# A change to a kernel

A Trainium2 kernel in raw Bass. Each change is traced through the code before it is run; then its result is given, and at the end why.

## The inputs

From the reference program:

~~~python
D_MODEL = 1024
BATCH = 1
SEQ = 512
DEPTH = 1
DEC_BATCH = 8
DEC_SEQ = 1
PAST_LEN = 4096
PAGE_SIZE = 128
PLE_DIM = 256
A_WIDTH = D_MODEL
A_GROUPS = 8
A_GROUP_DIM = A_WIDTH // A_GROUPS
A_CHUNK = 128
GLA_HEADS = 4
GLA_DK = D_MODEL // 2 // GLA_HEADS
GLA_DV = D_MODEL // GLA_HEADS
GLA_RANK = 16
GLA_TAU = 16.0
GLA_CHUNK = 16
PEER_HEADS = 8
PEER_NKEYS = 128
PEER_N = PEER_NKEYS * PEER_NKEYS
PEER_DKEY = 256
PEER_TOPK = 16
PEER_BLOCK = 128
DEEPNORM_ALPHA = (2.0 * DEPTH) ** 0.25
DEEPNORM_BETA = (8.0 * DEPTH) ** -0.25
LN_EPS = 1e-5
IN_SIZES = (A_WIDTH, A_WIDTH, GLA_HEADS * GLA_DK, GLA_HEADS * GLA_DK, GLA_HEADS * GLA_DV, GLA_HEADS * GLA_DV, GLA_RANK, D_MODEL, D_MODEL)
IN_COLS = sum(IN_SIZES)
kernel_name = 'hybrid_gmlp_gla_peer_decoder_step'
_drawn_inputs = setup_inputs
def setup_inputs(seed: int = 0) -> dict:
    key = jax.random.key(seed)
    ks = jax.random.split(key, 32)
    def nrm(k, shape, scale):
        return jax.random.normal(k, shape, jnp.float32) * scale
    return {
        'x_prompt': nrm(ks[0], (BATCH, SEQ, D_MODEL), 1.0),
        'x_sample': nrm(ks[1], (DEC_BATCH, DEC_SEQ, D_MODEL), 1.0),
        'state_gla': nrm(ks[2], (DEPTH, DEC_BATCH, GLA_HEADS, GLA_DK, GLA_DV), 0.5),
        'p_prompt': nrm(ks[3], (DEPTH, BATCH, SEQ, PLE_DIM), 1.0),
        'p_sample': nrm(ks[4], (DEPTH, DEC_BATCH, DEC_SEQ, PLE_DIM), 1.0),
        'w_in': nrm(ks[5], (DEPTH, D_MODEL, IN_COLS), D_MODEL ** -0.5),
        'w_s': nrm(ks[6], (DEPTH, A_GROUPS, A_CHUNK, A_CHUNK), A_CHUNK ** -0.5),
        'b_s': 1.0 + nrm(ks[7], (DEPTH, A_GROUPS, A_CHUNK), 0.1),
        'ln_v_g': 1.0 + nrm(ks[8], (DEPTH, A_WIDTH), 0.05),
        'ln_v_b': nrm(ks[9], (DEPTH, A_WIDTH), 0.02),
        'w_gk': nrm(ks[10], (DEPTH, GLA_RANK, GLA_HEADS * GLA_DK), GLA_RANK ** -0.5),
        'b_gk': nrm(ks[11], (DEPTH, GLA_HEADS * GLA_DK), 0.1),
        'gla_norm_g': 1.0 + nrm(ks[12], (DEPTH, GLA_DV), 0.05),
        'w_br_a': nrm(ks[13], (DEPTH, A_WIDTH, D_MODEL), A_WIDTH ** -0.5),
        'w_br_b': nrm(ks[14], (DEPTH, GLA_HEADS * GLA_DV, D_MODEL), (GLA_HEADS * GLA_DV) ** -0.5),
        'w_o': nrm(ks[15], (DEPTH, D_MODEL, D_MODEL), DEEPNORM_BETA * D_MODEL ** -0.5),
        'ln1_g': 1.0 + nrm(ks[16], (DEPTH, D_MODEL), 0.05),
        'ln1_b': nrm(ks[17], (DEPTH, D_MODEL), 0.02),
        'peer_wq': nrm(ks[18], (DEPTH, D_MODEL, PEER_HEADS * PEER_DKEY), D_MODEL ** -0.5),
        'peer_keys': nrm(ks[19], (DEPTH, PEER_HEADS, 2, PEER_NKEYS, PEER_DKEY // 2), (PEER_DKEY // 2) ** -0.5),
        'peer_u': nrm(ks[20], (DEPTH, PEER_N, D_MODEL), D_MODEL ** -0.5),
        'peer_v': nrm(ks[21], (DEPTH, PEER_N, D_MODEL), DEEPNORM_BETA),
        'ln2_g': 1.0 + nrm(ks[22], (DEPTH, D_MODEL), 0.05),
        'ln2_b': nrm(ks[23], (DEPTH, D_MODEL), 0.02),
        'w_pe': nrm(ks[24], (DEPTH, PLE_DIM, D_MODEL), PLE_DIM ** -0.5),
        'w_pg': nrm(ks[25], (DEPTH, D_MODEL, D_MODEL), D_MODEL ** -0.5),
    }
def setup_inputs(seed=0):
    import zlib
    import numpy as np
    out = dict(_drawn_inputs(seed))
    spreads = {}
    factors = {'ln_v_b': 2.857, 'ln2_b': 3.224}
    for name, (base, spread) in spreads.items():
        noise = np.random.default_rng([zlib.crc32(name.encode()), seed]).standard_normal(out[name].shape)
        drawn = base * np.exp(spread * noise) if base else spread * noise
        out[name] = __import__('jax').numpy.asarray(drawn.astype(out[name].dtype))
    for name, factor in factors.items():
        out[name] = (out[name] * factor).astype(out[name].dtype)
    return out
~~~

## The kernel

This version passes the check below. Parts that the changes do not touch are left out, as marked.

~~~python
import math
from contextlib import ExitStack
import concourse.bass as bass
from concourse import mybir
F32 = mybir.dt.float32
U32 = mybir.dt.uint32
ALU = mybir.AluOpType
ACT = mybir.ActivationFunctionType
AX = mybir.AxisListType
D = 1024
T, S = 512, 8
N = T + S
NT = T // 128
KC = D // 128
G = 8
H, DK, DV, RANK = 4, 128, 256, 16
PH, NK, TOPK = 8, 128, 16
SLOTS = PH * TOPK
# ... lines 19 to 22 left out
BC = 256
BLOCKS = [f"{name}{i}" for name, width in (("q", H * DK), ("k", H * DK), ("v", D), ("va", D), ("ua", D), ("r", D),
                                           ("ga", D), ("gb", D), ("bra", D), ("brb", D)) for i in range(width // BC)]
TILES = ((0, 1), (2, 3, NT))
NG = (256, 256 + S)
CW = 256 + S
# ... lines 29 to 37 stand in the diff
def group(j):
    return 0 if j < 2 else 1
def rows(j):
    return 128 if j < NT else S
def cols(j):
    return slice(128 * j, 128 * j + rows(j))
# ... lines 44 to 49 left out
def weave(a, b):
    out, done = [], 0
    for i, e in enumerate(a):
        out.append(e)
# ... lines 54 to 57 left out
def mixers(g):
# ... lines 59 to 83 left out
    vln = [("vln", j, part) for j in TILES[g] for part in range(2)]
    out += weave(ua, vln)
    out += weave(columns(g, "ga"), [("job", g, "z", half, j) for j in TILES[g] for half in range(2)])
    out += columns(g, "bra")
# ... lines 88 to 90 left out
def queries(g):
    return [("job", g, "wq", i, j) for i in range(PH) for j in TILES[g]]
def cost(e):
    if e[0] == "job":
        return {"low": 1.5, "decay": 1.0, "wo": 3.8, "wq": 3.8, "att": 1.2, "o": 1.6, "kv": 1.0, "ot": 1.0, "z": 2.0,
                "outer": 1.4, "os": 3.2, "sk": 1.0, "t1": 1.0, "t2": 1.0}.get(e[2], 3.6)
    return 1.0
def spread_over(events, first, last):
    table, total, run = {}, sum(cost(e) for e in events), 0.0
    start = first[0] * TOPK + first[1]
    n = last[0] * TOPK + last[1] - start + 1
    for e in events:
        at = start + min(int(run / total * n), n - 1)
        table.setdefault(divmod(at, TOPK), []).append(e)
# ... lines 105 to 108 left out
def rest(j):
    return turn(1, "t2", j) + [("job", 1, w, s, j) for s in range(4) for w in ("pg", "pe")]
def choice(j, h):
    parts = [("route", j, h, part) for part in range(ROUTE_PARTS)]
    return parts[:2] + [("q turn", j, h), ("scores", j, h)] + parts[2:]
def choices_at():
    table = {}
    def put(events, step, slots):
        for e, k in zip(events, slots):
            table.setdefault(divmod(TOPK * step + k, TOPK), []).append(e)
    for r in range(1, ITERS):
        if r == 1:
            put(choice(0, 1), -1, (1, 2, 2, 3, 4, 5, 6, 7, 8))
        elif r - 3 in range(SAMPLE_ROUTES_AT - 1, SAMPLE_ROUTES_AT + 2):
            put(choice(*divmod(r, PH)), r - 3, (8, 9, 10, 11, 12, 13, 14, 15, 15))
        elif r == 2 * PH:
            put(choice(*divmod(r, PH)), r - 3, (7, 9, 10, 11, 13, 15, 16, 18, 20))
        else:
            put(choice(*divmod(r, PH)), r - 3, (5, 7, 8, 10, 12, 14, 16, 18, 20))
# ... lines 128 to 131 left out
def plan():
    x1 = [[("x1", j, part) for part in range(2)] for j in range(NT + 1)]
    wo, wq = out_rows(0), queries(0)
    out = mixers(0) + wo[:7] + x1[0][:1] + wo[7:] + x1[0][1:] + turn(0, "t1", 0) + wq[:1]
    out += choice(0, 0)
    out += x1[1] + turn(0, "t1", 1) + wq[1:2]
    second = out_rows(1) + [e for j in TILES[1] for e in x1[j]]
# ... lines 139 to 142 left out
    for j, at in REST_AT.items():
        for k, e in enumerate(rest(j)):
            behind.setdefault((at, k + 2), []).append(e)
    choices = choices_at()
    for n in range(-1, ITERS + 1):
        for k in range(TOPK):
            if n == SAMPLE_DOTS_AT and k % 2 == 0:
# ... lines 150 to 163 stand in the diff
                    out.append(("spread", n // 2))
            if n >= 1 and k % 4 == 3:
                out.append(("sums", n - 1, k - 3))
            b = (TOPK * (n - SAMPLE_DOTS_AT) + k + 1) // 2
            if k % 2 and b in range(S):
                out += [("job", 1, "row", b, s) for s in range(2)]
            out += choices.get((n, k), [])
# ... lines 171 to 177 stand in the diff
ON_DVE = ("kv", "ot", "outer", "brb", "z", "bra", "wo", "pe", "row", "ssum")
ACT_DONE = {e: n + 1 for n, e in enumerate(e for e in JOB if e[2] not in ON_DVE)}
DVE_DONE = {e: n + 1 for n, e in enumerate(e for e in JOB if e[2] in ON_DVE)}
JOB_AT = list(JOB)
BANKS = 3
FIRST = 32 - S
def stream_of(g):
    order = [(name, 2 if name in ("q", "k") else 4) for name in ("q", "k", "v", "r", "gb", "brb", "va", "ua", "ga", "bra")]
    out = [(g, name, i) for name, n in order for i in ((2, 3, 0, 1) if name == "gb" else range(n))]
    out += [(g, "wo", i, half) for i in range(2) for half in range(2)]
    return out + [(g, "wq", i, half) for i in range(PH // 2) for half in range(2)]
STREAM = stream_of(0) + stream_of(1)
AT = {b: s for s, b in enumerate(STREAM)}
def last_job(b):
    return max(n for e, n in JOB.items() if e[1:3] == b[:2] and e[3] // (2 if b[1] in ("wo", "wq") else 1) == b[2])
def numbers(keys):
    return {k: n for n, k in enumerate(keys)}
ROUTE = numbers(e[1:3] for e in PLAN if e[0] == "route" and e[3] == 0)
LN = numbers(e[:2] for e in PLAN if e[0] in ("vln", "x1", "x2") and e[2] == 0)
X2 = numbers(e[1] for e in PLAN if e[0] == "x2" and e[2] == 0)
REST = numbers(e[4] for e in PLAN if e[0] == "job" and e[2:4] == ("pe", 3))
PT_IN = {j: sum(16 if i == NT else 128 for i in list(REST)[:REST[j] + 1]) for j in REST}
U_SAMPLE, V_SAMPLE = (SAMPLE_DOTS_AT + 1) * TOPK, (SAMPLE_SUMS_AT - 1) * TOPK
def u_number(n, k):
    before = k // 2 + 1 if n == SAMPLE_DOTS_AT + 1 else S if n > SAMPLE_DOTS_AT else 0
    return n * TOPK + k + before
def u_sample(b):
    return U_SAMPLE + 3 * b
def v_number(n, k):
    before = 4 * (1 + k // 8) if n == SAMPLE_SUMS_AT - 1 else S if n >= SAMPLE_SUMS_AT else 0
# ... lines 208 to 213 stand in the diff
                 w_o, ln1_g, ln1_b, w_q, keys_t, u_tab, v_tab, ln2_g, ln2_b, w_pe, w_pg,
                 y_all, st_p, st_s, cv_p, cv_s):
    with ExitStack() as ctx:
        def sem(name):
            return ctx.enter_context(nc.semaphore(name))
        def tensor(name, shape, dt=F32):
            return ctx.enter_context(nc.sbuf_tensor(name, shape, dt))
# ... lines 221 to 225 left out
        def at(off, *shape, dtype=F32):
            n = math.prod(shape)
            assert off + n <= WORDS, (off, n)
            placed.append(off)
            t = nc.alloc_sbuf_tensor_at(f"at{off}_{len(placed)}", [128, *shape], dtype, offset=base + 4 * off)
            return t[(slice(None),) * (1 + len(shape))]
        place = [0]
        def room(n):
            place[0] += n
            return place[0] - n
        def take(*shape):
            return at(room(math.prod(shape)), *shape)
        TW = KC * CW
        O_RING = room(RING * 2048)
        ring = [at(O_RING + 2048 * i, KC, BC) for i in range(RING)]
        ring_wide = [at(O_RING + 2048 * i, KC // 2, 512) for i in range(RING)]
        keysT = take(2 * PH, NK)
        O_X1 = room((NT + 1) * D)
# ... lines 244 to 251 stand in the diff
        gl = take(KC, RANK)
        bsrow = take(G * 128)[0:1]
        ubuf = [take(D) for _ in range(UB)]
        vbuf = [take(D) for _ in range(VB)]
        wpadV = [take(PAIR, 32) for _ in range(2)]
        Q = [take(PH, 256) for _ in range(2)]
        onehot = take(2, TOPK, TOPK)
        scores = onehot.rearrange("p a b c -> p (a b c)")[:, 0:2 * NK].rearrange("p (a b) -> p a b", a=2)
        cand = onehot.rearrange("p a b c -> p (a b c)")[:, 2 * NK:2 * NK + TOPK * TOPK]
        qT = take(2, 128)
        O_X, O_QK, O_R = room(TW), room(TW), room(TW)
        xT, qkT, rT = (at(o, KC, CW) for o in (O_X, O_QK, O_R))
        gbT, x1T, uaT = qkT, qkT, rT
        O_L = room(2592)
        logT, gaT = at(O_L, H, CW), at(O_L, KC, CW)
        Ep, Em = at(O_L + H * CW, H, 128), at(O_L + H * CW + 512, H, 128)
        o_at = O_L + H * CW
        oN = [at(o_at, H, DV), at(O_X1 + 2 * D, H, DV)]
        attS, knat = at(o_at + 1024, 2, 128), at(o_at + 1280, 2, 128)
        knatS = at(o_at + 1024, H, 128)[0:S]
        kpad = at(O_L, S, 128)[0:S]
        S0 = at(O_X1 + 2 * D, S, DV)
        mask, ones = take(128), take(128)
        aP = take(128)
        assert place[0] == WORDS, place[0]
        wpg = [at(O_RING, KC, 512), at(O_QK, KC, 512)]
        sg, pT = at(O_RING + 4096, D), at(O_RING + 5120, 2, 128)
        wpe = at(O_X, 2, D)
        x2T = at(O_L, KC, 128)
        idxS, gatesS = at(O_L + 1024, 2, TOPK, dtype=U32), at(O_L + 1056, 2, TOPK)
# ... lines 282 to 287 stand in the diff
        def q_of(j, h):
            return Q[j % 2][:, h, :] if j < NT else qS[:, h, :]
        ident = tensor("ident", [128, 128])
        idx = tensor("idx", [128, AHEAD, TOPK], U32)
        gates = tensor("gates", [128, AHEAD, TOPK])
        wgt, wT = tensor("wgt", [128, 2, PAIR]), tensor("wT", [128, 2, PAIR])
        idxV = [tensor(f"idxV{i}", [128, PAIR], U32) for i in range(4)]
        vals, e12 = (tensor(n, [128, 2, TOPK]) for n in ("vals", "e12"))
        abf = vals
        inds, abu = (tensor(n, [128, 2, TOPK], U32) for n in ("inds", "abu"))
        indf = tensor("indf", [128, 2, TOPK])
        top, ex, iota16 = (tensor(n, [128, TOPK]) for n in ("top", "ex", "iota16"))
        topi = tensor("topi", [128, TOPK], U32)
        iotau = tensor("iotau", [128, TOPK], U32)
        hraw, hact = (tensor(n, [128, 2, TOPK]) for n in ("hraw", "hact"))
# ... lines 303 to 315 left out
        Y = ctx.enter_context(nc.psum_tensor("Y", [128, 2, 512], F32))
        PJ = ctx.enter_context(nc.psum_tensor("PJ", [128, BANKS, 512], F32))
        R = ctx.enter_context(nc.psum_tensor("R", [128, 512], F32))
        XD = ctx.enter_context(nc.psum_tensor("XD", [128, 1024], F32))
        x_in = [sem(f"x_in{i}") for i in range(KC // 2)]
        x2_in, gl_in, small_in, row_in, ws_in = (sem(n) for n in ("x2_in", "gl_in", "small_in", "row_in", "ws_in"))
        blk_in = [sem(f"blk_in{i}") for i in range(RING)]
        lnv_in, ln1_in, ln2_in, keys_in = (sem(n) for n in ("lnv_in", "ln1_in", "ln2_in", "keys_in"))
        xr_in = [sem(f"xr_in{j}") for j in range(NT + 1)]
        wpg_in, wpe_in, pt_in = sem("wpg_in"), sem("wpe_in"), sem("pt_in")
        s0_in, s0_out = sem("s0_in"), sem("s0_out")
        const_ok, cst_v, pool_chain, act_chain, dve_chain = (sem(n) for n in (
            "const_ok", "cst_v", "pool_chain", "act_chain", "dve_chain"))
        pj_done, pj_act, pj_dve = sem("pj_done"), sem("pj_act"), sem("pj_dve")
        soft_part, mid_ok, fac_ok, ent_ok, e_ok, qk_ok = (sem(n) for n in (
            "soft_part", "mid_ok", "fac_ok", "ent_ok", "e_ok", "qk_ok"))
        att_ok, s_ok, ms_ok, sdo_ok, on_ok, kpad_ok, s0_new = (sem(n) for n in (
            "att_ok", "s_ok", "ms_ok", "sdo_ok", "on_ok", "kpad_ok", "s0_new"))
# ... lines 334 to 341 stand in the diff
        x3_ok, cv_out, stp_out, y_out = (sem(n) for n in ("x3_ok", "cv_out", "stp_out", "y_out"))
        block = ctx.enter_context(nc.Block())
        @block.sync
        def _(sp):
            def load_block(s):
                b = STREAM[s]
                if s >= RING:
                    sp.wait_ge(pj_done, last_job(STREAM[s - RING]) + 1)
# ... lines 350 to 355 left out
            def load_v_norm():
                sp.dma_start(lna_g, lnv_g.partition_broadcast(128)).then_inc(lnv_in, 16)
                sp.dma_start(lna_b, lnv_b.partition_broadcast(128)).then_inc(lnv_in, 16)
# ... lines 359 to 375 left out
                load_block(s)
            sp.dma_start(wsT, ws_t).then_inc(ws_in, 16)
            sp.dma_start(w00[:, :], ws0.partition_broadcast(S)).then_inc(row_in, 16)
            sp.dma_start(gng[:, :], gn_g).then_inc(row_in, 16)
            sp.dma_start(bsrow, b_s).then_inc(row_in, 16)
            load_v_norm()
# ... lines 382 to 389 stand in the diff
            rest_order = list(REST)
            for e in PLAN:
                if e[0] == "job":
                    for s in both.get(JOB[e], []):
                        if s + RING < len(STREAM):
                            load_block(s + RING)
                    if e == ("job", 0, "ga", 3, 1):
# ... lines 397 to 402 stand in the diff
                        sp.dma_start(wpe, w_pe).then_inc(wpe_in, 16)
                        load_p(rest_order[0])
                    if e[2:] == ("z", 1, NT):
                        sp.wait_ge(pj_done, JOB[e] + 1)
                        sp.wait_ge(cv_out, 32)
                        for j in TILES[1]:
                            sp.dma_start(x1[0:rows(j), j, :], x_all[cols(j), :]).then_inc(xr_in[j], 16)
                    if e[2:] == ("kv", 1, NT - 1):
                        sp.wait_ge(s_ok, 2 * NT)
                        sp.dma_start(st_p, Sst).then_inc(stp_out, 16)
                    if e[2] == "sk":
                        sp.wait_ge(pj_done, JOB["job", 1, "ot", 1, NT - 1] + 1)
                        sp.dma_start(S0, state[0]).then_inc(s0_in, 16)
                    if e[2] == "os":
                        h = e[3]
                        sp.wait_ge(s0_new, S * (h + 1))
                        sp.wait_ge(pj_done, JOB[e] + 1)
# ... lines 420 to 423 left out
                    if e[2:4] == ("pe", 3):
                        j = e[4]
                        i = REST[j]
                        if i + 1 < len(rest_order):
                            sp.wait_ge(pj_done, JOB[e] + 1)
                            load_p(rest_order[i + 1])
                        sp.wait_ge(x3_ok, 4 * (i + 1))
                        if j == NT:
                            sp.dma_start(y_all[cols(j), :], x1[0:S, j, :]).then_inc(y_out, 16)
                        else:
                            natural_order = y_all[cols(j), :].rearrange("(j c i) d -> c j i d", j=4, c=4)
                            for c in range(4):
                                sp.dma_start(natural_order[c], x1[32 * c:32 * c + 32, j, :]).then_inc(y_out, 16)
                elif e[0] == "vln" and e[2] == 1:
# ... lines 438 to 441 left out
                    if j in (1, NT):
                        sp.wait_ge(vn_ok, j + 1)
                        sp.dma_start(lna_g, ln1_g.partition_broadcast(128)).then_inc(ln1_in, 16)
                        sp.dma_start(lna_b, ln1_b.partition_broadcast(128)).then_inc(ln1_in, 16)
                elif e == ("x1", 1, 1):
                    sp.wait_ge(x1_ok, 2)
                    load_v_norm()
            sp.wait_ge(stp_out, 16)
# ... lines 450 to 453 left out
        def _(pool):
# ... lines 455 to 458 left out
            pool.iota(iotau[:, :], pattern=[[1, TOPK]], base=0, channel_multiplier=0).then_inc(pool_chain, 1)
            pool.wait_ge(pool_chain, 3)
            pool.tensor_copy(iota16[:, :], iotau[:, :]).then_inc(const_ok, 1)
            pool.affine_select(out=ident[:, :], in_=ident[:, :], compare_op=ALU.not_equal, fill=1.0, base=0,
                               pattern=[[-1, 128]], channel_multiplier=1).then_inc(const_ok, 1)
# ... lines 464 to 478 stand in the diff
                if n == SAMPLE_DOTS_AT:
# ... lines 480 to 485 stand in the diff
                    if n == SAMPLE_SUMS_AT and k % 8 == 0:
                        for b in range(k // 2, k // 2 + 4):
                            gather_v(v_sample(b), idxT[:, FIRST + b:FIRST + b + 1])
                    if n + 1 < ITERS:
                        gather_u(u_number(n + 1, k), idx[:, (n + 1) % AHEAD, k:k + 1])
                    if n >= 1:
                        g = tokens_of((n - 1) % 2 * TOPK + k)
                        gather_v(v_number(n - 1, k), idxV[(n - 1) // 2 % 4][:, g:g + 1])
        @block.scalar
        def _(act):
# ... lines 496 to 500 left out
            def evacuate(e):
                _, g, name, i, c = e if len(e) == 5 else (*e, None)
                ng = NG[g]
                src = PJ[:, JOB[e] % BANKS, :]
                act.wait_ge(pj_done, JOB[e] + 1)
# ... lines 506 to 530 left out
                elif name == "wq":
                    p = rows(c)
                    if c == NT:
                        act.wait_ge(x1_ok, NT + 1)
                        b = slice(i % 4 * 32, i % 4 * 32 + 32)
                        act.activation(qS[b, i // 4, :], src[b, 0:256], ACT.Copy).then_inc(pj_act, 1)
                        return
                    if g:
                        act.wait_ge(qt_done, ROUTE[c - 2, PH - 1] + 1)
# ... lines 540 to 581 left out
            def head_outputs(j, first, n, p, src):
                for i in range(n):
                    last = act.activation(oN[j % 2][0:p, first + i, :], src[0:p, i * DV:(i + 1) * DV], ACT.Square,
                                          accum_out=ss[0:p, j % 2, first + i:first + i + 1])
                link(last)
                act.activation(oN[j % 2][0:p, first:first + n, :], src[0:p, 0:n * DV].rearrange("p (a b) -> p a b", a=n),
                               ACT.Copy).then_inc(pj_act, 1)
            def route(j, h, part):
                r, q = ROUTE[j, h], q_of(j, h)
                if part == 0:
                    act.wait_ge(varr_ok, r + 1)
                    act.activation(sdR[:, :], mvR[:, :, 1:2].rearrange("p a b -> p (a b)"), ACT.Sqrt).then_inc(sdr_ok, 1)
                elif part == 1:
# ... lines 595 to 599 left out
                elif part == 5:
# ... lines 601 to 613 left out
            def spread(m):
                act.wait_ge(w_ok, m + 1)
                if m >= 2:
                    act.wait_ge(v_used, v_number(2 * m - 3, TOPK - 1) + 1)
# ... lines 618 to 625 left out
            for e in PLAN:
                what, args = e[0], e[1:]
                if what == "job":
                    if e in ACT_DONE:
                        evacuate(e)
                elif what == "soft":
                    soft_logs(*args)
                elif what == "decays":
                    decays(*args)
                elif what == "rms":
                    j = args[0]
# ... lines 637 to 639 left out
                elif what in ("vln", "x1", "x2") and args[1] == 0:
                    p, i = rows(args[0]), int(what == "x2")
                    act.wait_ge(var_ok, LN[what, args[0]] + 1)
                    act.activation(sd[i][0:p, :], mv[i][0:p, 1:2], ACT.Sqrt).then_inc(sd_ok, 1)
                elif what == "route":
                    route(*args)
                elif what == "q turn":
                    turned(*args)
                elif what == "scores":
                    take_scores(*args)
                elif what == "gelu":
                    n = args[0]
                    act.wait_ge(h_ok, n + 1)
                    act.activation(hact[:, n % 2, :], hraw[:, n % 2, :], ACT.Gelu_apprx_tanh).then_inc(g_ok, 1)
                elif what == "spread":
                    spread(*args)
                elif what == "sample dot" and args[0] == S - 1:
# ... lines 657 to 659 left out
        def _(v):
# ... lines 661 to 726 left out
            def sample_head(h):
                v.wait_ge(pj_act, ACT_DONE["job", 1, "sk", 0, NT])
                v.wait_ge(e_ok, NT + 1)
                if h:
                    v.wait_ge(pj_done, JOB["job", 1, "os", h - 1, NT] + 1)
# ... lines 732 to 735 left out
            def layernorm(what, j, part):
                p, i = rows(j), int(what == "x2")
                t = values(j)[0:p] if what == "vln" else x1[0:p, j, :]
                if part == 0:
                    if what == "vln":
                        v.wait_ge(pj_act, ACT_DONE["job", group(j), "va", 3, j])
                    elif what == "x1":
                        v.wait_ge(pj_dve, DVE_DONE["job", group(j), "wo", 3, j])
# ... lines 744 to 751 stand in the diff
                    link(v.bn_aggr(mv[i][0:p, :], bn[i][0:p].rearrange("p a b -> p (a b)")))
                    v.tensor_scalar(mv[i][0:p, 1:2], mv[i][0:p, 1:2], EPS, None, ALU.add).then_inc(var_ok, 1)
                    return
                loaded, n, gain, shift, done = {
                    "vln": (lnv_in, 32 * (group(j) + 1), lna_g, lna_b, vn_ok),
                    "x1": (ln1_in, 32 * (group(j) + 1), lna_g, lna_b, x1_ok),
                    "x2": (ln2_in, 32, ln2g, ln2b, x2_ok)}[what]
                v.wait_ge(sd_ok, LN[what, j] + 1)
# ... lines 760 to 765 left out
            def combine(e):
                _, g, name, i, c = e
                src, n = PJ[:, JOB[e] % BANKS, :], DVE_DONE[e]
                v.wait_ge(pj_done, JOB[e] + 1)
# ... lines 770 to 810 left out
                    return
                if name == "z":
                    p = rows(c)
                    v.wait_ge(pj_act, ACT_DONE["job", g, "ua", 3, 1])
                    t = uaT[:, 4 * i:4 * i + 4, local(c)]
                    v.tensor_tensor(t, t, src[:, 0:4 * p].rearrange("p (a b) -> p a b", a=4), ALU.mult).then_inc(pj_dve, 1)
# ... lines 817 to 824 stand in the diff
                        v.wait_ge(pj_dve, n)
                        v.sem_inc(u_used, 1)
                    if (i, c) == (S - 1, 1):
                        v.tensor_tensor(hS, hS2[:, 0, :], hS2[:, 1, :], ALU.add).then_inc(hs_ok, 1)
                    return
                if name == "ssum":
                    t = x1[0:S, NT, 512 * i:512 * i + 512]
                    if c:
                        v.wait_ge(pj_dve, DVE_DONE["job", 1, "ssum", i, 0])
# ... lines 834 to 840 left out
                elif name == "bra":
# ... lines 842 to 846 left out
                elif name == "wo":
                    p = rows(c)
                    v.wait_ge(xr_in[c], 16)
                    t = x1[0:p, c, 256 * i:256 * i + 256]
                    v.scalar_tensor_tensor(out=t, in0=t, scalar=ALPHA, in1=src[0:p, 0:256], op0=ALU.mult,
                                           op1=ALU.add).then_inc(pj_dve, 1)
                else:
                    p = rows(c)
                    v.wait_ge(pj_act, ACT_DONE["job", g, "pg", i, c])
                    s, t = sg[0:p, 256 * i:256 * i + 256], x1[0:p, c, 256 * i:256 * i + 256]
# ... lines 857 to 865 left out
            def route(j, h, part):
                p, r, q = 128, ROUTE[j, h], q_of(j, h)
                if part == 0:
# ... lines 869 to 875 left out
                elif part == 1:
# ... lines 877 to 881 left out
                elif part == 2:
                    v.wait_ge(sc_ok, r + 1)
                    top16(vals[0:p, 0, :], inds[0:p, 0, :], scores[0:p, 0, :])
                elif part == 3:
                    top16(vals[0:p, 1, :], inds[0:p, 1, :], scores[0:p, 1, :])
                    v.tensor_copy(indf[0:p], inds[0:p])
                elif part == 4:
                    link(v.tensor_tensor(cand[0:p].rearrange("p (a b) -> p a b", a=TOPK),
                                         vals[0:p, 0, :].unsqueeze(2).broadcast_to([p, TOPK, TOPK]),
                                         vals[0:p, 1, :].unsqueeze(1).broadcast_to([p, TOPK, TOPK]), ALU.add))
# ... lines 892 to 894 left out
                elif part == 5:
# ... lines 896 to 898 left out
                    link(v.tensor_tensor(onehot[0:p], abf[0:p].unsqueeze(3).broadcast_to([p, 2, TOPK, TOPK]),
                                         iota16[0:p].unsqueeze(1).unsqueeze(1).broadcast_to([p, 2, TOPK, TOPK]),
                                         ALU.is_equal))
                    link(v.tensor_tensor(onehot[0:p], onehot[0:p],
                                         indf[0:p].unsqueeze(2).broadcast_to([p, 2, TOPK, TOPK]), ALU.mult))
                    link(v.tensor_reduce(e12[0:p], onehot[0:p], AX.X, ALU.add))
                else:
                    v.wait_ge(exp_ok, r + 1)
                    link(v.reciprocal(soft[0:p, 2:3], soft[0:p, 1:2]))
                    m = (j * PH + h) % AHEAD
# ... lines 909 to 913 left out
                    if j < NT and h % 2:
                        pair = (j * PH + h) // 2
                        if pair >= 4:
                            v.wait_ge(v_used, v_number(2 * (pair - 4) + 1, TOPK - 1) + 1)
                        v.transpose(idxV[pair % 4][:, :], idx[:, m - 1:m + 1, :].rearrange("p a b -> p (a b)")).then_inc(
                            idxv_ok, 1)
            def dot(n, k):
                m = u_number(n, k)
# ... lines 922 to 929 stand in the diff
                    v.wait_ge(u_used, m + 1)
                    v.sem_inc(h_ok, 1)
            def weights(n):
                m, part = n // 2, slice(n % 2 * TOPK, n % 2 * TOPK + TOPK)
                v.wait_ge(g_ok, n + 1)
                link(v.tensor_tensor(wgt[:, m % 2, part], hact[:, n % 2, :], gates[:, n % AHEAD, :], ALU.mult))
# ... lines 936 to 939 left out
            for e in PLAN:
                what, args = e[0], e[1:]
                if what == "job":
                    if e in DVE_DONE and e[2] != "row":
                        combine(e)
                    if e[2] == "att":
                        v.wait_ge(pj_done, JOB[e] + 1)
                        v.tensor_tensor(attS, PJ[:, JOB[e] % BANKS, 0:256].rearrange("p (a b) -> p a b", a=2),
                                        mask.unsqueeze(1).broadcast_to([128, 2, 128]), ALU.mult).then_inc(att_ok, 1)
                elif what == "scan":
                    scan(*args)
                    if args[0] == 0:
                        constants()
                elif what == "decays":
                    decayed(*args)
                elif what == "rms":
                    output_norm(*args)
                elif what == "head":
# ... lines 958 to 963 stand in the diff
                    dot(*args)
                elif what == "weights":
                    weights(*args)
                elif what == "samples":
                    v.transpose(idxT, idxS.rearrange("p a b -> p (a b)")).then_inc(ids_ok, 1)
                    v.transpose(gateT, gatesS.rearrange("p a b -> p (a b)")).then_inc(ids_ok, 1)
                    link(v.memset(wpad, 0.0))
                elif what == "sample dot":
                    for half in range(2):
                        combine(("job", 1, "row", args[0], half))
                elif what == "sample weights":
                    v.wait_ge(gs_ok, 1)
                    v.wait_ge(ids_ok, 2)
                    v.tensor_tensor(wpad.rearrange("p a b -> p (a b)")[:, 0:S * S:S + 1], aS, gateT[:, FIRST:32],
                                    ALU.mult).then_inc(wpad_ok, 1)
        @block.tensor
        def _(pe):
            mm = nc.tensor.matmul
# ... lines 982 to 985 left out
            def job(e):
                _, g, name, i, c = e if len(e) == 5 else (*e, None)
                n, ng = JOB[e], NG[g]
# ... lines 989 to 994 left out
                if name == "low":
# ... lines 996 to 998 left out
                    for k in range(KC):
                        if g == 0 and k % 2 == 0:
                            pe.wait_ge(x_in[k // 2], 16)
                        last = mm(out[0:RANK, 0:ng], gl[:, k, :], xT[:, k, 0:ng], start=k == 0, stop=k == KC - 1)
                elif name == "decay":
                    pe.wait_ge(pj_act, ACT_DONE["job", g, "low", 0])
                    pe.wait_ge(small_in, 32)
                    last = mm(out[:, 0:ng], wgk[:, i * DK:(i + 1) * DK], gkl[:, 0:ng], start=True, stop=True)
                elif name in ("v", "va"):
                    w, p = ring[block_of(g, name, i)], rows(c)
                    for k in range(KC):
                        last = mm(out[0:p, 0:BC], xT[:, k, local(c)], w[:, k, :], start=k == 0, stop=k == KC - 1)
                elif name in ("wo", "wq"):
# ... lines 1012 to 1019 left out
                    for k in range(KC):
# ... lines 1021 to 1023 left out
                        last = mm(out[0:32 if sample_q else p, 0:256], src[:, k, columns_of], w[:, k % 4, i % 2 * 256:i % 2 * 256 + 256],
                                  start=k == 0, stop=k == KC - 1)
                elif name == "pg":
# ... lines 1027 to 1029 left out
                    for k in range(KC):
                        last = mm(out[0:p, 0:256], x2T[:, k, 0:p], wpg[i // 2][:, k, i % 2 * 256:i % 2 * 256 + 256],
                                  start=k == 0, stop=k == KC - 1)
                elif name == "pe":
# ... lines 1034 to 1036 left out
                    for k in range(2):
                        last = mm(out[0:p, 0:256], pT[:, k, 0:p], wpe[:, k, 256 * i:256 * i + 256], start=k == 0, stop=k == 1)
                elif name == "att":
                    pe.wait_ge(qk_ok, c + 1)
                    for a in range(2):
                        h = 2 * i + a
                        mm(out[:, a * 128:(a + 1) * 128], qkT[:, H + h, local(c)], qkT[:, h, local(c)], start=True, stop=True)
# ... lines 1044 to 1046 left out
                elif name == "o":
# ... lines 1048 to 1053 left out
                    for a in range(2):
                        h = 2 * i + a
                        last = mm(out[:, a * DV:(a + 1) * DV], attS[:, a, :], values(c)[:, h * DV:(h + 1) * DV], start=True,
                                  stop=c == 0)
                        if c:
                            last = mm(out[:, a * DV:(a + 1) * DV], qkT[:, h, local(c)], Sst[:, h, :], start=False, stop=True)
                elif name == "kv":
                    pe.wait_ge(pj_act, ACT_DONE["job", g, "att", i, c])
                    for a in range(2):
                        h = 2 * i + a
                        last = mm(out[:, a * DV:(a + 1) * DV], knat[:, a, :], values(c)[:, h * DV:(h + 1) * DV], start=True,
# ... lines 1065 to 1075 left out
                elif name == "outer":
                    pe.wait_ge(kpad_ok, 2 * i + 1)
                    for b in (2 * c, 2 * c + 1):
                        last = mm(out[:, b % 2 * DV:(b % 2 + 1) * DV], kpad[:, b, :], values(NT)[0:S, i * DV:(i + 1) * DV],
                                  start=True, stop=True)
                elif name == "os":
                    pe.wait_ge(kpad_ok, 2 * i + 2)
                    pe.wait_ge(s0_new, S * (i + 1))
                    for b in range(S):
                        last = mm(out[0:S, 0:DV], qpad[:, b, :], S0[:, b, :], start=b == 0, stop=b == S - 1)
                elif name == "z":
# ... lines 1087 to 1089 left out
                    for a in range(4):
# ... lines 1091 to 1093 left out
                        mm(out[:, a * p:(a + 1) * p], values(c)[0:p, k * 128:(k + 1) * 128], w, start=True, stop=False)
                        last = mm(out[:, a * p:(a + 1) * p], ones[0:1, :], b, start=False, stop=True)
                elif name in ("t1", "t2"):
                    p = rows(c)
                    if name == "t1":
                        pe.wait_ge(x1_ok, c + 1)
                    else:
                        pe.wait_ge(x2_ok, X2[c] + 1)
                    for a in range(4):
                        k = 4 * i + a
                        last = nc.tensor.transpose(out[:, a * 128:a * 128 + p], x1[0:p, c, k * 128:(k + 1) * 128],
                                                   ident[0:p, 0:p])
                elif name == "row":
                    pe.wait_ge(x1_ok, NT + 1)
                    last = mm(out, ident[0:S, i:i + 1].broadcast_to([S, 128]), x1[0:S, NT, 512 * c:512 * c + 512], start=True,
                              stop=True)
                elif name == "ssum":
# ... lines 1111 to 1118 stand in the diff
                    if name == "bra":
                        pe.wait_ge(pj_dve, DVE_DONE["job", g, "z", 1, TILES[g][-1]])
                    elif name == "brb":
                        pe.wait_ge(pj_dve, DVE_DONE["job", g, "ot", 1, TILES[g][-1]])
                    w = ring[block_of(g, name, i)]
                    for k in range(KC):
                        last = mm(out[:, 0:ng], w[:, k, 128 * c:128 * c + 128], src[:, k, 0:ng], start=k == 0,
                                  stop=k == KC - 1)
                last.then_inc(pj_done, 1)
                if name == "ssum" and i:
                    pe.wait_ge(pj_done, n + 1)
                    pe.sem_inc(v_used, 4)
# ... lines 1131 to 1138 left out
            def make_scores(j, h):
# ... lines 1140 to 1142 left out
                for i in range(2):
                    out = R[:, 256 + i * 128:384 + i * 128]
                    if j < NT:
                        last = mm(out, qT[:, i, :], keysT[:, 2 * h + i, :], start=True, stop=True)
                        continue
                    for a in range(4):
                        b = slice(32 * a, 32 * a + 32)
                        last = mm(out[b], qT[:, i, b], keysT[:, 2 * (4 * h + a) + i, :], start=True, stop=True)
                last.then_inc(s_done, 1)
            def sums(n, k):
                d = n * TOPK + k
                j, first, final = n // PH, d % SLOTS == 0, d % SLOTS == SLOTS - 4
                if first:
                    if j:
                        pe.wait_ge(y_read, j)
                    pe.wait_ge(ap_ok, 2)
                    for s in range(2):
# ... lines 1160 to 1178 stand in the diff
                what, args = e[0], e[1:]
                if what == "job":
                    job(e)
                elif what == "q turn":
                    turn_queries(*args)
                elif what == "scores":
                    make_scores(*args)
                elif what == "sums":
                    sums(*args)
def kernel(**inputs):
# ... lines 1189 to 1191 left out
    a = {k: np.asarray(t) for k, t in inputs.items()}
# ... lines 1193 to 1196 left out
    starts = {"ua": 0, "va": D, "q": 2 * D, "k": 2 * D + 512, "v": 3 * D, "r": 4 * D,
              "ga": 5 * D + RANK, "gb": 6 * D + RANK}
    blocks = []
    for name in BLOCKS:
        kind, i = name[:-1], int(name[-1])
        if kind == "bra":
# ... lines 1203 to 1207 left out
        blocks.append(chunked(src[:, c:c + BC], BC)[0])
    x_all = np.concatenate([a["x_prompt"][0], a["x_sample"][:, 0]])
    p_all = np.concatenate([a["p_prompt"][0, 0], a["p_sample"][0, :, 0]])
    ins = {
# ... lines 1212 to 1216 left out
        "w_gkl": chunked(w_in[:, 5 * D:5 * D + RANK], RANK)[0],
# ... lines 1218 to 1227 left out
        "keys_t": a["peer_keys"][0].reshape(2 * PH, NK, 128).transpose(2, 0, 1),
        "u_tab": a["peer_u"][0], "v_tab": a["peer_v"][0],
        "ln2_g": a["ln2_g"][0], "ln2_b": a["ln2_b"][0],
        "w_pe": a["w_pe"][0].reshape(2, 128, D).transpose(1, 0, 2),
        "w_pg": chunked(a["w_pg"][0], 512),
    }
    outs = {"y_all": (N, D), "st_p": (DK, H, DV), "st_s": (H, DK, S, DV), "cv_p": (128, D), "cv_s": (S, D)}
    nc = bacc.Bacc("TRN2", target_bir_lowering=False, num_devices=1)
    arrays, aps = {}, []
    for name, t in ins.items():
        arrays[f"in_{name}"] = np.ascontiguousarray(t)
        aps.append(nc.dram_tensor(f"in_{name}", t.shape, F32, kind="ExternalInput").ap())
    for name, shape in outs.items():
        aps.append(nc.dram_tensor(f"out_{name}", shape, F32, kind="ExternalOutput").ap())
# ... lines 1242 to 1244 left out
    return (y[:T].reshape(1, T, D), y[T:].reshape(S, 1, D),
            r["out_st_p"].transpose(1, 0, 2).reshape(1, 1, H, DK, DV),
            r["out_st_s"].transpose(2, 0, 1, 3).reshape(1, S, H, DK, DV),
            r["out_cv_p"].reshape(1, 1, 128, D), r["out_cv_s"].reshape(1, S, 1, D))
~~~

## The check

Each version is built for the chip and then run in the instruction-level simulator with its race detector on. The run must end, and the outputs must be finite and agree with the reference within bounds. A version can fail by a data race, a semaphore race, a deadlock, NaN or inf, wrong values, a read of memory that it has not written, or a refusal by the build. The simulator fills memory that was never written with NaN and refuses most reads of bytes that still belong to an earlier tile.

## Change 1, to the kernel above

~~~diff
--- before.py
+++ after.py
@@ -29,9 +29,11 @@
 RING = 3
 ROUTE_PARTS = 7
 AHEAD = 4
-UB, VB = 6, 8
+ITERS = NT * PH
+UB, VB = 6, 10
+LATE, END = 15, ITERS - 1
+X2_OF_FIRST = 2 * PH
 PAIR = 2 * TOPK
-ITERS = NT * PH
 SAMPLE_ROUTES_AT = 21
 SAMPLE_DOTS_AT, SAMPLE_SUMS_AT = 26, 28
 REST_AT = {0: 18, 1: 20, 2: 27, NT: 30}
@@ -150,14 +152,18 @@
                 out.append(("sample dot", k // 2))
             if n == SAMPLE_SUMS_AT and k == 0:
                 out.append(("sample weights",))
-            if n == SAMPLE_SUMS_AT and k in (3, 11):
-                out += [("job", 1, "ssum", s, k // 8) for s in range(2)]
-            if n == SAMPLE_SUMS_AT and k in (13, 15):
-                out.append(("x2", NT, k // 2 - 6))
+            if n == SAMPLE_SUMS_AT and k in (2, 3, 10, 11):
+                out.append(("job", 1, "ssum", k % 2, k // 8))
+            if n == SAMPLE_SUMS_AT + 1 and k in (5, 7):
+                out.append(("x2", NT, k // 2 - 2))
             if n + 1 < ITERS:
                 out.append(("dots", n + 1, k))
-            if n > PH and n % PH == 1 and k in (1, 3):
+            if n > PH and n % PH == 1 and k == 1:
+                out.append(("y", n // PH - 1))
+            if n > 2 * PH and n % PH == 1 and k in (1, 3):
                 out.append(("x2", n // PH - 1, k // 2))
+            if n == X2_OF_FIRST and k in (9, 11):
+                out.append(("x2", 0, k // 2 - 4))
             if n in range(ITERS) and k == 1:
                 out.append(("weights", n))
                 if n % 2:
@@ -171,7 +177,7 @@
             out += behind.get((n, k), [])
         if n + 1 < ITERS:
             out.append(("gelu", n + 1))
-    out += [("x2", NT - 1, part) for part in range(2)] + rest(NT - 1)
+    out += [("y", NT - 1)] + [("x2", NT - 1, part) for part in range(2)] + rest(NT - 1)
     return out
 PLAN = plan()
 JOB = {e: n for n, e in enumerate(e for e in PLAN if e[0] == "job")}
@@ -208,6 +214,20 @@
     return n * TOPK + k + before
 def v_sample(b):
     return V_SAMPLE + b % 4 + 12 * (b // 4)
+def places(first, total, more):
+    free, out, uses, holder = list(range(first)), [], {}, {}
+    for m in range(total):
+        free = more.get(m, []) + free
+        slot = free.pop(0)
+        out.append((slot, uses.get(slot, 0), holder.get(slot)))
+        uses[slot], holder[slot] = uses.get(slot, 0) + 1, m
+        free.append(slot)
+    return out
+U_LATE, V_LATE, V_END = u_number(LATE + 1, 0), v_number(LATE - 1, 0), v_number(END - 1, 4)
+U_PLACE = places(UB, u_number(ITERS - 1, TOPK - 1) + 1, {U_LATE: [UB]})
+U_LAST = sorted((m, slot) for slot, m in {p[0]: m for m, p in enumerate(U_PLACE)}.items())
+V_PLACE = places(VB, v_number(ITERS - 1, TOPK - 1) + 1,
+                 {V_LATE: [VB, VB + 1], V_END: [VB + 2 + slot for _, slot in U_LAST]})
 def tokens_of(k):
     return 8 * (k % 4) + k // 4
 def decoder_step(nc, x_all, x_t, state, p_t, w_blk, w_gkl, w_gk, b_gk, ws_t, ws0, b_s, lnv_g, lnv_b, gn_g,
@@ -244,8 +264,8 @@
         x1 = at(O_X1, NT + 1, D)
         O_LNA = room(2 * D)
         lna_g, lna_b = at(O_LNA, D), at(O_LNA + D, D)
-        qS = at(O_LNA, 2, 256)
-        ln2g, ln2b = take(D), take(D)
+        ln2g, ln2b = lna_g, lna_b
+        O_WS = place[0]
         wsT = take(G, 128)
         Sst = take(H, DV)
         gkl, wgk = take(CW)[0:RANK], take(H * DK)[0:RANK]
@@ -282,6 +302,10 @@
         idxT, gateT = at(O_L + 1088, PAIR, dtype=U32), at(O_L + 1120, PAIR)
         wpad = at(O_L + 1280, S, S)
         hS, aS = (at(O_L + 1344 + S * i, S) for i in range(2))
+        qS = at(O_L + 1392, 2, 256)
+        vbuf += [at(O_WS + D * i, D) for i in range(2)]
+        ubuf.append(at(O_WS + 2 * D, D))
+        vbuf += ubuf
         hS2 = at(O_L + 1376, 2, S)
         def values(j):
             return x1[:, 2 + j % 2, :] if j < NT else x1[:, NT, :]
@@ -334,8 +358,8 @@
         var_ok, sd_ok, vn_ok, m_ok, x1_ok, x2_ok = (sem(n) for n in ("var_ok", "sd_ok", "vn_ok", "m_ok", "x1_ok", "x2_ok"))
         varr_ok, sdr_ok, nmr_ok, qn_ok, qt_done, qt_ok, s_done, sc_ok, exp_in, exp_ok, route_ok, idxv_ok = (sem(n) for n in (
             "varr_ok", "sdr_ok", "nmr_ok", "qn_ok", "qt_done", "qt_ok", "s_done", "sc_ok", "exp_in", "exp_ok", "route_ok", "idxv_ok"))
-        u_in = [sem(f"u_in{i}") for i in range(UB)]
-        v_in = [sem(f"v_in{i}") for i in range(VB)]
+        u_in = [sem(f"u_in{i}") for i in range(len(ubuf))]
+        v_in = [sem(f"v_in{i}") for i in range(len(vbuf))]
         u_used, v_used, h_ok, g_ok, w_ok, wpv_ok, ap_ok, y_done, y_read = (sem(n) for n in (
             "u_used", "v_used", "h_ok", "g_ok", "w_ok", "wpv_ok", "ap_ok", "y_done", "y_read"))
         hs_ok, gs_ok, wpad_ok, ids_ok = (sem(n) for n in ("hs_ok", "gs_ok", "wpad_ok", "ids_ok"))
@@ -382,8 +406,6 @@
             for j in range(2):
                 sp.dma_start(x1[:, j, :], x_all[cols(j), :]).then_inc(xr_in[j], 16)
             sp.dma_start(keysT, keys_t).then_inc(keys_in, 16)
-            sp.dma_start(ln2g, ln2_g.partition_broadcast(128)).then_inc(ln2_in, 16)
-            sp.dma_start(ln2b, ln2_b.partition_broadcast(128)).then_inc(ln2_in, 16)
             both = {}
             for s, b in enumerate(STREAM):
                 both.setdefault(last_job(b), []).append(s)
@@ -397,6 +419,9 @@
                         sp.wait_ge(pj_done, JOB[e] + 1)
                         sp.dma_start(xT, x_t[:, :, 256:N]).then_inc(x2_in, 16)
                     if e == ("job", 1, "wq", PH - 1, NT):
+                        sp.wait_ge(x1_ok, NT + 1)
+                        sp.dma_start(ln2g, ln2_g.partition_broadcast(128)).then_inc(ln2_in, 16)
+                        sp.dma_start(ln2b, ln2_b.partition_broadcast(128)).then_inc(ln2_in, 16)
                         sp.wait_ge(pj_done, JOB[e] + 1)
                         for i in range(2):
                             sp.dma_start(wpg[i], w_pg[i]).then_inc(wpg_in, 16)
@@ -464,15 +489,19 @@
             pool.affine_select(out=mask, in_=mask, compare_op=ALU.is_ge, fill=0.0, base=0,
                                pattern=[[1, 128]], channel_multiplier=-1).then_inc(const_ok, 1)
             def gather_u(m, rows_of):
-                if m >= UB:
-                    pool.wait_ge(u_used, m - UB + 1)
-                pool.indirect_dma_start(ubuf[m % UB], None, u_tab, bass.IndirectOffsetOnAxis(rows_of, 0)).then_inc(
-                    u_in[m % UB], 16)
+                slot, _, held_by = U_PLACE[m]
+                if held_by is not None:
+                    pool.wait_ge(u_used, held_by + 1)
+                pool.indirect_dma_start(ubuf[slot], None, u_tab, bass.IndirectOffsetOnAxis(rows_of, 0)).then_inc(
+                    u_in[slot], 16)
             def gather_v(m, rows_of):
-                if m >= VB:
-                    pool.wait_ge(v_used, m - VB + 1)
-                pool.indirect_dma_start(vbuf[m % VB], None, v_tab, bass.IndirectOffsetOnAxis(rows_of, 0)).then_inc(
-                    v_in[m % VB], 16)
+                slot, _, held_by = V_PLACE[m]
+                if held_by is not None:
+                    pool.wait_ge(v_used, held_by + 1)
+                elif slot >= VB + 2:
+                    pool.wait_ge(u_used, dict((s, u) for u, s in U_LAST)[slot - VB - 2] + 1)
+                pool.indirect_dma_start(vbuf[slot], None, v_tab, bass.IndirectOffsetOnAxis(rows_of, 0)).then_inc(
+                    v_in[slot], 16)
             for n in range(-1, ITERS + 1):
                 if n + 1 < ITERS:
                     pool.wait_ge(route_ok, ROUTE[divmod(n + 1, PH)] + 1)
@@ -480,6 +509,9 @@
                     pool.wait_ge(ids_ok, 2)
                 if n >= 1:
                     pool.wait_ge(idxv_ok, (n - 1) // 2 + 1)
+                if n == LATE:
+                    pool.wait_ge(pj_done, JOB["job", 1, "bra", 3, 1] + 1)
+                    pool.wait_ge(stp_out, 16)
                 for k in range(TOPK):
                     if n == SAMPLE_DOTS_AT and k % 2 == 0:
                         gather_u(u_sample(k // 2), idxT[:, FIRST + k // 2:FIRST + k // 2 + 1])
@@ -744,8 +776,6 @@
                     elif j == NT:
                         v.wait_ge(pj_dve, DVE_DONE["job", 1, "ssum", 1, 1])
                     else:
-                        v.wait_ge(y_done, j + 1)
-                        v.tensor_copy(t.rearrange("p (a b) -> p a b", a=2), Y[:, :, :]).then_inc(y_read, 1)
                         v.wait_ge(y_read, j + 1)
                     count(v.bn_stats(bn[i][0:p, 0, :], t[:, 0:512]))
                     link(v.bn_stats(bn[i][0:p, 1, :], t[:, 512:1024]))
@@ -817,8 +847,9 @@
                     return
                 if name == "row":
                     m = u_sample(i)
-                    v.wait_ge(u_in[m % UB], 16 * (m // UB + 1))
-                    t = ubuf[m % UB][:, 512 * c:512 * c + 512]
+                    slot, before, _ = U_PLACE[m]
+                    v.wait_ge(u_in[slot], 16 * (before + 1))
+                    t = ubuf[slot][:, 512 * c:512 * c + 512]
                     v.tensor_tensor_reduce(out=t, in0=t, in1=src, scale=1.0, scalar=0.0, op0=ALU.mult, op1=ALU.add,
                                            accum_out=hS2[:, c, i:i + 1]).then_inc(pj_dve, 1)
                     if c:
@@ -922,8 +953,9 @@
                 if n % PH == 0 and k == 0:
                     v.wait_ge(x1_ok, n // PH + 1)
                     link(v.tensor_copy(XD[:, :], x1[:, n // PH, :]))
-                v.wait_ge(u_in[m % UB], 16 * (m // UB + 1))
-                t = ubuf[m % UB]
+                slot, before, _ = U_PLACE[m]
+                v.wait_ge(u_in[slot], 16 * (before + 1))
+                t = ubuf[slot]
                 v.tensor_tensor_reduce(out=t, in0=t, in1=XD[:, :], scale=1.0, scalar=0.0, op0=ALU.mult,
                                        op1=ALU.add, accum_out=hraw[:, n % 2, k:k + 1]).then_inc(u_used, 1)
                 if k == TOPK - 1:
@@ -958,6 +990,10 @@
                     sample_head(*args)
                 elif what in ("vln", "x1", "x2"):
                     layernorm(*e)
+                elif what == "y":
+                    j = args[0]
+                    v.wait_ge(y_done, j + 1)
+                    v.tensor_copy(x1[:, j, :].rearrange("p (a b) -> p a b", a=2), Y[:, :, :]).then_inc(y_read, 1)
                 elif what == "route":
                     route(*args)
                 elif what == "dots":
@@ -1111,8 +1147,9 @@
                     pe.wait_ge(wpad_ok, 1)
                     for b in range(4 * c, 4 * c + 4):
                         m = v_sample(b)
-                        pe.wait_ge(v_in[m % VB], 16 * (m // VB + 1))
-                        last = mm(out[0:S, :], wpad[:, b, :], vbuf[m % VB][:, 512 * i:512 * i + 512], start=b % 4 == 0,
+                        slot, before, _ = V_PLACE[m]
+                        pe.wait_ge(v_in[slot], 16 * (before + 1))
+                        last = mm(out[0:S, :], wpad[:, b, :], vbuf[slot][:, 512 * i:512 * i + 512], start=b % 4 == 0,
                                   stop=b % 4 == 3)
                 else:
                     src = {"bra": uaT, "brb": rT}.get(name, xT)
@@ -1160,19 +1197,20 @@
                         mm(Y[:, s, :], aP, x1[:, j, 512 * s:512 * s + 512], start=True, stop=False)
                 if d % PAIR == 0:
                     pe.wait_ge(wpv_ok, d // PAIR + 1)
-                four = [v_number(n, k + i) for i in range(4)]
-                for m in four:
-                    pe.wait_ge(v_in[m % VB], 16 * (m // VB + 1))
+                four = [V_PLACE[v_number(n, k + i)][0] for i in range(4)]
+                for m in range(v_number(n, k), v_number(n, k) + 4):
+                    slot, before, _ = V_PLACE[m]
+                    pe.wait_ge(v_in[slot], 16 * (before + 1))
                 for s in range(2):
-                    for i, m in enumerate(four):
+                    for i, slot in enumerate(four):
                         g = tokens_of((d + i) % PAIR)
                         c = g // 8
                         last = mm(Y[32 * c:32 * c + 32, s, :], wpadV[d // PAIR % 2][:, g, :],
-                                  vbuf[m % VB][:, 512 * s:512 * s + 512], start=False, stop=final)
+                                  vbuf[slot][:, 512 * s:512 * s + 512], start=False, stop=final)
                         if s == 1:
                             last.then_inc(v_used, 1)
                 if final:
-                    pe.wait_ge(v_used, four[3] + 1)
+                    pe.wait_ge(v_used, v_number(n, k + 3) + 1)
                     pe.sem_inc(y_done, 1)
             pe.wait_ge(const_ok, 5)
             for e in PLAN:
~~~

### Trace

1. Hunks in order.
- Constants: `VB` 8 to 10, plus `LATE` = 15, `END` = 31 and `X2_OF_FIRST` = 16.
- `plan`: ssum jobs at k = 2, 3, 10, 11. Sample x2 moves to step 29. `y` events are new, and tile 0's x2 moves to step 16. The tail gains ("y", 3).
- `places` builds `U_PLACE`, `V_PLACE` and `U_LAST`.
- SBUF: ln2g/ln2b alias lna_g/lna_b, and qS moves to O_L+1392. Two V slots and one U slot lie from O_WS, and vbuf also receives every U buffer.
- Semaphore lists are resized. The ln2 loads move to the last wq job of group 1.
- Pool: gathers follow the tables, with new waits at n = 15.
- DVE: the Y copy leaves `layernorm`. `row`, `dot`, ssum and `sums` index through the tables.

2. Space. `take(D), take(D)` leaves and two more vbuf entries enter, so 2048 words go and 2048 come. `assert place[0] == WORDS` still holds. The late buffers use `at`, which does not move `place`. Semaphores grow by 1 for u_in and 11 for v_in; the printed ones total about 110, under the 256 of the Trainium skill's overview.

3. Slot table. vbuf is 10, then two late ones (10, 11), then ubuf with its appended seventh entry: 19 in all. `V_END` adds `VB + 2 + slot` for slots 0..6, giving 12..18. The append precedes `vbuf += ubuf`, so index 18 exists. u_in has 7 entries and v_in 19.

4. `places` by hand for V. m = 0..9 take slots 0..9 with no holder. m = 10 takes slot 0, uses 1, holder 0, so Pool waits v_used >= 1 and the reader waits v_in[0] >= 32. At m = V_LATE = v_number(14,0) = 224, free becomes [10, 11] + old, so 224 and 225 have no holder and m = 226 resumes the oldest slot. One gather per semaphore is in flight, because the next on a slot waits for its holder's use. That meets the DMA page's rule of one semaphore per in-flight slot.

5. Does any late slot get filled before its old contents are dead? O_WS spans wsT 1024, Sst 1024, gkl 264, wgk 512, gl 128, bsrow 1024 words. The three buffers cover 3072: all of wsT and Sst, then gkl, wgk, gl and the first 120 words of bsrow. The first U user is u_number(16,0), gathered at n = 15; the first V user is v_number(14,0), also at n = 15. Both follow `if n == LATE`, which waits for pj_done of ("bra", 3, 1) in group 1. PE matmuls finish in program order, so the low, decay, z, o and kv jobs of group 1 before it are done. Bra itself waits for z's combine.

6. Sst is also written by DVE and read by the st_p DMA. `sp.wait_ge(s_ok, 2 * NT)` precedes that DMA and Pool waits `stp_out` 16, so both are ordered. Hidden DVE lines could read this area, but nothing printed does so after bra.

7. Can that Pool wait cycle? x1 of group 1 must precede choice(2,0), placed at step 13. Hence bra's event lies before 13 and needs dots no later than about 14, whose gathers were issued before Pool's n = 15. No cycle appears.

8. U buffers as V slots. V_END = v_number(30,4) is gathered at n = 31, where `n + 1 < ITERS` is false, so no U gather follows. The seven gathers from V_END take 12..18, holder None, and enter `elif slot >= VB + 2`, which waits u_used past that slot's last U number. `dot` writes t in place and increments u_used on that same instruction, so the wait covers the write. Dots for 31 sit in plan step 30, ahead of sums of 30; no cycle.

9. Sample numbering. V_SAMPLE = 432; samples take 432..435 and 444..447. Iteration 27 takes 436..443 and 448..455. PE at step 28: ssum(0,0) at k=2, then ssum(1,0) at k=3 before sums(27,0), so v_used reaches 436 before counting 436..439. At k=7 it reaches 444. At k=11 ssum(1,1) adds 4 before sums(27,8). The order agrees with the numbers. `last` and the DVE wait on ssum(i,0) keep their order too. Wpad is ready from k=0.
The U side: samples 432+3b, with u_number(27,k) = 433+k+k//2; k=0 gives 433, k=1 gives 434, and sample 1 is 435. In order.

10. `y` events. n = 9, 17, 25 at k = 1 give tiles 0, 1, 2, and the tail gives 3. Sums of tile 0 end at (8,15), and PE's next first group at (9,3) waits y_read 1. DVE copies at (9,1), so no cycle. x1[:, j] was read by the aP matmul before y_done. The bn_stats still waits `y_read, j + 1`. The Y copy has one PSUM input and an SBUF output, which is legal.

11. x2 order: 0 at 16, 1 at 17, 2 at 25, NT at 29, 3 at the tail. Each part 0 is followed by its part 1 before the next, so mv[1] and bn[1] are not shared. `LN` and `X2` are derived from PLAN. Rests at 18, 20, 27 and 30 each come after their x2.

12. qS at O_L+1392..1904. Neighbours: hS2 ends at 1392 and x2T ends at 1024. gaT of group 1 covers 0..2112. ACT writes qS after `x1_ok, NT + 1`, which follows wo, which follows the bra combines reading gaT. oN[0], Ep and Em are older still. Eight wq jobs fill four 32-partition slices times two, so all of qS is written.

13. ln2 over lna. The load waits `x1_ok, NT + 1`, the last reader of lna; qS no longer lives there. No later loader of lna exists in group 1. The x2 part 1 waits `ln2_in` 32, both DMAs.

14. Can that wait cycle? DVE needs ln2 at (16,11). SP issues it at the event wq(7, NT), after the block load tied to wq(5, NT): the last wq stream entry that triggers a load is (2, half 0), as s + 3 < len(STREAM). So SP needs PE only through wq(5, NT), 18 of 24 wq jobs. Those start about step 13 and must all end before pg at 18, which needs wpg loaded at the same event. If wq(5, NT) fell behind a DVE-dependent ACT event after (16,11), such as a route part or gelu(17), the engines could hang. The placing lines 139 to 142 are left out, so this stays open, though X2_OF_FIRST appears placed late enough.

15. Weighing: the slot tables, aliases and counts close on printed lines. The riskiest access is the late buffers over wsT and Sst, closed by the `pj_done` and `stp_out` waits at `LATE`. The residual doubt is a hang at tile 0's x2 over ln2_in. The forecast is a pass.

Verdict before the run: it passes the check (chance of passing: 80 in 100).

### Result

The version passed the check.

## Why change 1 passed

A near version failed with a data race:

~~~text
RaceCondition: Single-core race (core 0)
WRITE(at31624_29_77) without proper synchronization with prior op READ(at31624_29_77) which is PE instruction #3209, but this WRITE is only synchronized with PE instructions through #3205. The current op is SDMA packets on SWDGE queue 0 (qPoolDynamic) engines 0,1,2,3,4,5,6,7,8,9,10,11,12,13,14,15 (#924 on engine 0).
Prior Instruction I-15118 :  PE Matmult wait:S[v_in6]>=640 out=[dt.float32@PJ_set+512:[[1536, 8], [1, 512]]] in=[dt.float32@at31624_29_77_set:[[1024, 128], [1, 512]], dt.float32@at50248_66_114_set:[[64, 128], [1, 8]]] start_tensor_calc=True stop_tensor_calc=False tile_size=(128, 32) tile_position=(0, 0) 
[cut]
~~~

From that version to this one:

~~~diff
--- before.py
+++ after.py
@@ -153,6 +153,6 @@
             if n == SAMPLE_SUMS_AT and k == 0:
                 out.append(("sample weights",))
-            if n == SAMPLE_SUMS_AT and k in (4, 6, 12, 14):
-                out.append(("job", 1, "ssum", k % 8 // 2 - 2, k // 8))
+            if n == SAMPLE_SUMS_AT and k in (2, 3, 10, 11):
+                out.append(("job", 1, "ssum", k % 2, k // 8))
             if n == SAMPLE_SUMS_AT + 1 and k in (5, 7):
                 out.append(("x2", NT, k // 2 - 2))
~~~

Releases of V buffers are only counted. `pool.wait_ge(v_used, held_by + 1)` is sound only if PE finishes gathers in the order of their numbers. Samples 0 to 3 are 432..435, and `sums(27, 0)` is 436..439.

This version puts ssum at `k in (2, 3, 10, 11)`. Both halves precede `sums(27, 0)` at k = 3, since ssum is appended earlier in that trip. `pe.sem_inc(v_used, 4)` therefore takes the count from 432 to 436 after the sample reads. The second pair likewise goes from 444 to 448 before `sums(27, 8)`.

The near version placed ssum at 4, 6, 12 and 14. There `sums(27, 0)` raised v_used to 436 first. Gather 444 needs only 433, so it could overwrite sample 0's buffer under the ssum matmul.

The message fits: V_PLACE gives 432 slot 6, with 22 uses up to 216 and the 18th after that, so 16 × 40 = 640, the printed `S[v_in6]>=640`. `[1, 8]` columns and `start_tensor_calc=True` fit b = 0. Slot 6's next number is 444, sample 4; that it is the writer is likely, as the message does not name the gather.

The rule comes from the code's counting; the message confirms it.

On a chip. No chip run of this version is shown, and a pass in the simulator leaves that open.

The trace in hindsight. The forecast was right. Step 9 decided it: it puts ssum(0,0) and ssum(1,0) before sums(27,0), and ssum(1,1) before sums(27,8). Recounted, v_used goes 432, 436, 440, 444, 448, 452, as the step implies. It did not say which gather a wrong order would release; step 15 named the late buffers as riskiest instead. Steps 5 and 7 rest partly on left-out lines of `mixers` and the placing of group 1, and step 14 on the omitted lines it names. The pass settles, for the simulator, step 14's doubt of a hang over `ln2_in` and step 7's doubt of a cycle at `LATE`.

To carry over. When buffers are released by one running count, check that the consumer retires them in exactly the numbering order whenever its events are moved, including the order of appends inside one trip of the plan.
